# A change to a kernel

A Trainium2 kernel in Tile. Each change is traced through the code before it is run; then its result is given, and at the end why.

## The inputs

From the reference program:

~~~python
D_MODEL = 1024
BATCH = 1
SEQ = 1024
DEPTH = 2
CTX_LEN = 256
GRID_W = 64
Q_BLOCK = 128
ROPE_BASE = 10000.0
EPS = 1e-6
GQA_HEADS = 8
GQA_KV_HEADS = 2
GQA_HEAD_DIM = 64
MLA_HEADS = 8
MLA_Q_RANK = 256
MLA_KV_RANK = 128
MLA_NOPE_DIM = 64
MLA_ROPE_DIM = 32
MLA_V_DIM = 64
ATTN_WIDTH = GQA_HEADS * GQA_HEAD_DIM + MLA_HEADS * MLA_V_DIM
ATTN_SPLITS = (GQA_HEADS * GQA_HEAD_DIM, GQA_KV_HEADS * GQA_HEAD_DIM, GQA_KV_HEADS * GQA_HEAD_DIM,
               MLA_Q_RANK, MLA_KV_RANK, MLA_ROPE_DIM, ATTN_WIDTH)
ATTN_IN = (GQA_HEADS + 2 * GQA_KV_HEADS) * GQA_HEAD_DIM + MLA_Q_RANK + MLA_KV_RANK + MLA_ROPE_DIM + ATTN_WIDTH
HY_WIDTH = D_MODEL
HY_ORDER = 2
HY_SHORT = 3
HY_BANDS = 16
HY_EMB = 1 + 2 * HY_BANDS
HY_FFN = 64
HY_FAST_DECAY = 0.3
HY_SLOW_DECAY = 1.5
HY_DECAY_TARGET = 1e-2
CONV_CH = D_MODEL // 2
CONV_WIDTH = 31
SB_HEADS = 8
SB_HEAD_DIM = 64
SB_WIDTH = SB_HEADS * SB_HEAD_DIM
EV_IN = 2 * CONV_CH + 3 * SB_WIDTH
EV_OUT_IN = CONV_CH + SB_WIDTH
def setup_inputs(seed=0):
    out = dict(first_inputs(seed))
    for name, value in second_inputs(seed + 1).items():
        if name != "x":
            out[name + "_2"] = value
    return out
def setup_inputs(seed=0):
    import zlib
    import numpy as np
    out = dict(_drawn_inputs(seed))
    spreads = {}
    factors = {'attn_q_norm': 5.718,
     'attn_k_norm': 7.489,
     'mla_q_norm': 6.615,
     'hy_conv_b': 17.534,
     'hy_freq': 4.135,
     'ev_dw_b_2': 3.386,
     'ev_ln_b_2': 4.556,
     'ev_q_g_2': 3.668,
     'ev_k_g_2': 5.114,
     'od_rg_b_2': 25.375,
     'od_ig_b_2': 8.0,
     'hy_ffn_b2': 3.209}
    for name, (base, spread) in spreads.items():
        noise = np.random.default_rng([zlib.crc32(name.encode()), seed]).standard_normal(out[name].shape)
        drawn = base * np.exp(spread * noise) if base else spread * noise
        out[name] = __import__('jax').numpy.asarray(drawn.astype(out[name].dtype))
    for name, factor in factors.items():
        out[name] = (out[name] * factor).astype(out[name].dtype)
    return out
~~~

## The kernel

This version passes the check below. Parts that the changes do not touch are left out, as marked.

~~~python
import math
import numpy as np
import concourse.bass as bass
import concourse.tile as tile
from concourse import mybir
F32 = mybir.dt.float32
F32R = mybir.dt.float32r
I32 = mybir.dt.int32
U32 = mybir.dt.uint32
AF = mybir.ActivationFunctionType
ALU = mybir.AluOpType
AX = mybir.AxisListType
PSUM = bass.MemoryType.PSUM
# ... lines 14 to 49 left out
class Kern:
# ... lines 51 to 62 left out
    def mm3(self, ps, wh, wl, xh, xl, first, last):
        nc = self.nc
        nc.tensor.matmul(ps, wh, xh, start=first, stop=False)
        nc.tensor.matmul(ps, wh, xl, start=False, stop=False)
        nc.tensor.matmul(ps, wl, xh, start=False, stop=last)
    def act(self, out, in_, func, **kw):
# ... lines 69 to 84 left out
        self.act_run.append(ins)
# ... lines 86 to 188 left out
    def phase_a(self, first, lat_ab, ctx_ab):
        tc = self.tc
        with tc.tile_pool(name="a_dram", bufs=1, space=DRAM) as dr:
# ... lines 192 to 196 left out
            self._a_project(first, lat_ab, ctx_ab, S)
# ... lines 198 to 228 left out
    def _a_project(self, first, lat_ab, ctx_ab, S):
        tc, nc, a = self.tc, self.nc, self.a
        PARTS = ((0, 512), (512, 512), (T, TC))
        with tc.tile_pool(name="a_h", bufs=1) as hp, tc.tile_pool(name="a_w", bufs=2) as wp:
            hh = hp.tile([P, KT, TK], F32R, name="hh")
            hl = hp.tile([P, KT, TK], F32R, name="hl")
            x0_pool, ps0, xt, r = first
            ps0.release()
            pp = tc.alloc_tile_pool(name="a_ps", bufs=8, space=PSUM)
            with tc.tile_pool(name="a_x", bufs=2) as xp:
# ... lines 239 to 295 left out
            def store(x, dst, off, step, hs, d, pitch, part, rep=1):
                t0, n = part
                hl_ = [tp.tile([P, 512], F32R, name="st" + q, tag="st" + q)[:x.shape[0], :n] for q in "hl"]
# ... lines 299 to 407 left out
    def _a_attend(self, o, S):
        tc, nc = self.tc, self.nc
        NK = TK // P
        with tc.tile_pool(name="at_in", bufs=2) as ip, tc.tile_pool(name="at_w", bufs=2) as wp, \
                tc.tile_pool(name="at_s", bufs=1, space=PSUM) as sp, \
                tc.tile_pool(name="at_t", bufs=3, space=PSUM) as tp, \
                tc.tile_pool(name="at_p", bufs=1, space=PSUM) as pp:
# ... lines 415 to 418 left out
            st = {}
            def load(h):
# ... lines 421 to 436 left out
                else:
# ... lines 438 to 450 left out
                    else:
                        d["kv"] = st[h - 1]["kv"]
# ... lines 453 to 461 left out
                else:
                    d["o"], d["g"] = st[h - 1]["o"], st[h - 1]["g"]
                st[h] = d
            def guess(h, g, j, mx):
                q, k = st[h]["guess"]
# ... lines 467 to 471 left out
            def guess_row(h, g, mx):
# ... lines 473 to 475 left out
                nc.scalar.copy(st[h]["row"][:, g * 512:(g + 1) * 512], r[0:1])
            def main(h, g, kb, acc, ps_o):
                d = st[h]
                ks = slice(kb * P, (kb + 1) * P)
                qs = slice(g * 512, (g + 1) * 512)
                ps = tp.tile([P, 512], F32, name="st", tag="st")
# ... lines 482 to 494 left out
            def finish(h, g, ps_o, accs):
                d = st[h]
# ... lines 497 to 522 left out
            for i, (h, g) in enumerate(todo):
# ... lines 524 to 533 left out
                for kb in range(NK):
                    pend.append(main(h, g, kb, acc, ps_o))
# ... lines 536 to 544 left out
    def out_proj(self, o, w, x, gate_col, x_src=None):
        tc, nc = self.tc, self.nc
        with tc.tile_pool(name="o_x", bufs=1) as xp, tc.tile_pool(name="o_w", bufs=2) as wp, \
                tc.tile_pool(name="o_ps", bufs=4, space=PSUM) as pp:
# ... lines 549 to 598 left out
    def hy_spectra(self, ks, invn):
        tc, nc, a = self.tc, self.nc, self.a
        with tc.tile_pool(name="sp_c", bufs=1) as cp, tc.tile_pool(name="sp_w", bufs=2) as wp, \
                tc.tile_pool(name="sp_ps", bufs=6, space=PSUM) as pp, \
                tc.tile_pool(name="sp_pf", bufs=2, space=PSUM) as pf:
# ... lines 604 to 607 left out
            with tc.tile_pool(name="sp_m", bufs=1) as mp:
# ... lines 609 to 645 left out
            with tc.tile_pool(name="sp_s", bufs=2) as sp:
                gen = None
                for o in range(2):
                    for ch in range(4):
                        sh = [sp.tile([P, 8, 256], F32R, name=f"sd{i}", tag=f"sd{i}") for i in range(4)]
                        sh.append(sp.tile([P, 256], F32, name="skip", tag="skip"))
# ... lines 652 to 659 left out
    def _filters(self, o, ch, sh, invn, const, wp, pf):
# ... lines 661 to 680 left out
        for i in range(4):
# ... lines 682 to 684 left out
            for d in range(2):
# ... lines 686 to 702 left out
                fb.append(f)
# ... lines 704 to 725 left out
                for mat, j in terms:
                    for kr in range(2):
                        self.mm3(ps[:, m], fh[:, kr, mat, ms], fl[:, kr, mat, ms], sh[2 * d][:, j * 2 + kr],
                                 sh[2 * d + 1][:, j * 2 + kr], c == 0, c == n - 1 and not skip)
                        c += 1
                if skip:
                    nc.tensor.matmul(ps[:, m], self.ones1, sh[4], start=False, stop=True)
            next(beside, None)
            self.step()
            return ps.rearrange("p m c -> p (m c)")
        def w(name, bufs=2):
            return wp.tile([P, 512], F32, name=name, tag=name, bufs=bufs)
        TT, GT = nc.vector.tensor_tensor, nc.gpsimd.tensor_tensor
        ADD, SUB = ALU.add, ALU.subtract
        for d in range(2):
            kt = [w("kt", 4) for _ in range(4)]
            c0, c2, s1, s2 = (0, 2, ((1, 1), (3, 3)), ((5, 1), (8, 3))) if d == 0 else \
                (4, 6, ((5, 1), (7, 3)), ((1, 1), (9, 3)))
            p2 = base(d, ((c2, 2),))
            e2 = w("e2", 3)
            nc.scalar.copy(e2, p2)
            p0 = base(d, ((c0, 0),), d == 0)
            u, v, qs = w("ku"), w("kv"), w("kq")
            TT(out=u, in0=p0, in1=e2, op=ADD)
            TT(out=v, in0=p0, in1=e2, op=SUB)
            b = base(d, s1)
            q = base(d, s2)
            nc.scalar.copy(qs, q)
            TT(out=kt[0], in0=b, in1=u, op=ADD)
            TT(out=kt[1], in0=u, in1=b, op=SUB)
            GT(out=kt[2], in0=qs, in1=v, op=ADD if d == 0 else SUB)
            GT(out=kt[3], in0=v, in1=qs, op=SUB if d == 0 else ADD)
            for q in range(4):
                nc.sync.dma_start(ks[o, ch, :, 2 * q + d].rearrange("p m c -> p (m c)"), kt[q])
        for _ in beside:
            pass
    def hy_project(self, x, x_pool, ab, parts):
        tc, nc, a = self.tc, self.nc, self.a
        with tc.tile_pool(name="b_h", bufs=1) as hp, tc.tile_pool(name="b_w", bufs=2) as wp, \
                tc.tile_pool(name="b_ps", bufs=2, space=PSUM) as ps1, \
                tc.tile_pool(name="b_pp", bufs=3, space=PSUM) as pp:
            hh = hp.tile([P, KT, T], F32R, name="hh")
            hl = hp.tile([P, KT, T], F32R, name="hl")
            self.norm_h(x, ab, hh, hl, ps1)
            x_pool.release()
            fwd = self.hy_conv_load()
            tp = tc.alloc_tile_pool(name="b_t", bufs=2)
            for n in range(32):
                self.step(3)
                if n % 2 == 0:
                    wc = self.wload(wp, a["w_hy_in"][:, n * 1024:(n + 2) * 1024], KT, 256)
                ps = pp.tile([P, T], F32, name="pj", tag="pj")
                self.proj_tile(ps, wc, n % 2 * P, hh, hl)
                u = tp.tile([P, T], F32, name="u", tag="u", bufs=4)
                j = n if n < 16 else 16 + (n - 16) // 2
                if n < 16 or n % 2 == 0:
                    cw = [self.vec("hy_conv_w", 24 * i + j) for i in range(3)]
                    nc.scalar.activation(u, ps, AF.Identity, bias=self.vec("hy_conv_b", j), scale=cw[1])
                    nc.vector.scalar_tensor_tensor(out=u[:, 1:], in0=ps[:, :T - 1], scalar=cw[0], in1=u[:, 1:],
                                                   op0=ALU.mult, op1=ALU.add)
                    nc.vector.scalar_tensor_tensor(out=u[:, :T - 1], in0=ps[:, 1:], scalar=cw[2], in1=u[:, :T - 1],
                                                   op0=ALU.mult, op1=ALU.add)
                    if n >= 16:
                        gated = u
                        continue
                else:
                    self.act(u, ps, AF.Silu)
                    nc.gpsimd.tensor_tensor(out=u, in0=u, in1=gated, op=ALU.mult)
                nc.sync.dma_start(parts[j], u)
            tp.release()
        return fwd
    def hy_conv_load(self):
        pool = self.tc.alloc_tile_pool(name="c_c", bufs=1, side="right")
        m = [pool.tile([P, 2, 8, 256], F32R, name="c_f" + q) for q in "hl"]
        for i, t in enumerate(m):
            for h in range(2):
                self.nc.gpsimd.dma_start(t[:, h], self.a["dft_f"][i][:, h, 0:8])
        return pool, m
    def hy_conv(self, fwd, ks, invn, parts, z1, zo):
        tc, nc = self.tc, self.nc
# ... lines 806 to 812 stand in the diff
            gh, gl = [wp.tile([P, 2, 8, 256], F32R, name="c_g" + q, bufs=1) for q in "hl"]
            def w2(name):
                return wp.tile([P, 2, 512], F32, name=name, tag="w", bufs=10)
            def tt(e, out, x, y, op):
                e.tensor_tensor(out=out, in0=x, in1=y, op=op)
                return out
            st = [{"o": o, "q": q, "src": (z1 if o else parts), "y": {}} for o, q in units]
            def load_u(d):
                d["us"] = []
                for c in range(2):
                    u = wp.tile([P, T], F32, name="u", tag="u", bufs=2)
                    nc.sync.dma_start(u, d["src"][d["q"] * 2 + c])
                    d["us"].append(u.rearrange("p (k r j) -> p j k r", k=2, j=4))
            def load_k(d, v):
                k = wp.tile([P, 2, 512], F32, name="kk", tag="kk", bufs=4)
                nc.sync.dma_start(k, ks[d["o"], d["q"], :, 2 * v:2 * v + 2].rearrange("p v m c -> p v (m c)"))
                d.setdefault("k", []).append(k)
            def load_x(d, c):
                ct = d["q"] * 2 + c
                x = wp.tile([P, T], F32, name="part", tag="part", bufs=2)
                nc.sync.dma_start(x, parts[8 * (d["o"] + 1) + ct])
                return x
            def residues(d, i):
                if i == 0:
                    d["uh"] = wp.tile([P, 8, 256], F32R, name="uh", tag="uh", bufs=1)
                    d["ul"] = wp.tile([P, 8, 256], F32R, name="ul", tag="ul", bufs=1)
                ps = pt_p.tile([P, 2, 2, P], F32, name="pt", tag="pt")
                for kr in range(2):
                    for c in range(2):
                        nc.tensor.transpose(ps[:, kr, c], d["us"][c][:, i, kr], self.ident)
                self.split(d["uh"][:, 2 * i:2 * i + 2], d["ul"][:, 2 * i:2 * i + 2],
                           ps.rearrange("p k c n -> p k (c n)"))
            def transform(d, i):
                def base(mat, j):
                    ps = pp.tile([P, 2, 256], F32, name="fb", tag="fb")
                    for m in range(2):
                        ms = slice(m * P, (m + 1) * P)
                        for kr in range(2):
                            self.mm3(ps[:, m], fh[:, kr, mat, ms], fl[:, kr, mat, ms], d["uh"][:, j * 2 + kr],
                                     d["ul"][:, j * 2 + kr], kr == 0, kr == 1)
                    return ps.rearrange("p m c -> p (m c)")
                j0, sine = i // 2, i % 2
                if i == 0:
                    d["X"], d["Y"], d["Z"], d["W"] = [None] * 4
                e = wp.tile([P, 512], F32, name="e", tag="e")
                nc.scalar.copy(e, base(4 * sine + j0 + 2, j0 + 2))
                p0 = base(4 * sine + j0, j0)
                plus = "Y" if j0 else "X"
                if not sine:
                    d[plus] = w2(plus)
                if i in (0, 1):
                    d["ZW"[i]] = w2("ZW"[i])
                tt(V, d[plus][:, sine], p0, e, ADD)
                if i == 1:
                    tt(V, d["W"][:, 1], e, p0, SUB)
                else:
                    tt(V, d["W"][:, 0] if sine else d["Z"][:, j0], p0, e, SUB)
            def spread(d, i):
                x, y = ("X", "Y") if i == 0 else ("Z", "W")
                x, y = d[x], d[y]
                s = w2("us")
                tt(V, s, x, y, ADD)
                tt(G if i else V, y, x, y, SUB)
                d.setdefault("u", []).extend((s, y))
            def product(d, v, e):
                u, k = d["u"][v], d["k"][v]
                t, y = w2("t"), w2("y")
                tt(e, t, u, k, MUL)
                tt(e, u, u, k[:, ::-1], MUL)
                tt(e, y[:, 0], t[:, 0], t[:, 1], SUB)
                tt(e, y[:, 1], u[:, 0], u[:, 1], ADD)
                d["y"][v] = y
            def gather(d, i):
                y0, y1 = d["y"][2 * i], d["y"][2 * i + 1]
                if i == 0:
                    d["ae"] = tt(V, w2("ae"), y0, y1, ADD)
                    d["bf"] = tt(G, y1, y0, y1, SUB)
                else:
                    d["ch"], d["gd"] = w2("ch"), w2("gd")
                    tt(V, d["ch"][:, 0], y0[:, 0], y1[:, 0], ADD)
                    tt(V, d["ch"][:, 1], y0[:, 1], y1[:, 1], SUB)
                    tt(G, d["gd"][:, 0], y0[:, 1], y1[:, 1], ADD)
                    tt(V, d["gd"][:, 1], y0[:, 0], y1[:, 0], SUB)
            PAIRS = (("ae", "ch", ADD, (0, 6)), ("bf", "gd", ADD, (1, 5)), ("ae", "ch", SUB, (2, 4)),
                     ("bf", "gd", SUB, (3, 7)))
            def merge(d, i):
                if i == 0:
                    d["ph"] = wp.tile([P, 8, 512], F32R, name="ph", tag="ph", bufs=1)
                    d["pl"] = wp.tile([P, 8, 512], F32R, name="pl", tag="pl", bufs=1)
                x, y, op, (r0, r1) = PAIRS[i]
                t = tt(G if i == 1 else V, w2("pq") if i < 2 else d[y], d[x], d[y], op)
                step = r1 - r0
                hi, lo = [q[:, r0:r1 + (1 if step > 0 else -1):step] for q in (d["ph"], d["pl"])]
                nc.scalar.copy(hi, t)
                return lambda: tt(G if i == 1 else V, lo, t, hi.bitcast(F32), SUB)
            def inverse(d, c, h):
                if h == 0:
                    d.setdefault("xy", []).append((wp.tile([P, T], F32, name="yo", tag="yo", bufs=2), load_x(d, c)))
                py = py_p.tile([P, 2, 256], F32, name="py", tag="py")
                for j in range(2):
                    k = 0
                    for m in range(2):
                        for i in range(2):
                            r = i * 4 + h * 2 + j
                            cs = slice(m * 256 + c * P, m * 256 + (c + 1) * P)
                            self.mm3(py[:, j], d["ph"][:, r, cs], d["pl"][:, r, cs], gh[:, m, r], gl[:, m, r],
                                     k == 0, k == 3)
                            k += 1
                return py
            def output(d, c, h, py):
                ct = d["q"] * 2 + c
                y, x = [t.rearrange("p (r j) -> p j r", j=4)[:, 2 * h:2 * h + 2] for t in d["xy"][c]]
                nc.vector.scalar_tensor_tensor(out=y, in0=py, scalar=invn[:, d["o"] * 8 + ct:d["o"] * 8 + ct + 1],
                                               in1=x, op0=MUL, op1=MUL)
# ... lines 927 to 958 stand in the diff
                if s == 0:
                    for i, t in enumerate((gh, gl)):
# ... lines 961 to 974 stand in the diff
        with tc.tile_pool(name="e_h", bufs=1) as hp, tc.tile_pool(name="e_w", bufs=2) as wp, \
                tc.tile_pool(name="e_ps", bufs=2, space=PSUM) as ps1, \
                tc.tile_pool(name="e_pp", bufs=3, space=PSUM) as pp:
            hh = hp.tile([P, KT, T], F32R, name="hh")
            hl = hp.tile([P, KT, T], F32R, name="hl")
            self.norm_h(x, ab, hh, hl, ps1)
            x_pool.release()
            tp = tc.alloc_tile_pool(name="e_t", bufs=2)
            U = T + 30
            wc = None
            for n in range(4):
                ps = []
                for g in range(2):
                    wc = self.wload(wp, a["w_ev_in"][:, (n * 2 + g) * 1024:(n * 2 + g + 1) * 1024], KT, P)
                    p = pp.tile([P, T], F32, name="pj", tag="pj")
                    self.proj_tile(p, wc, 0, hh, hl)
                    ps.append(p)
                sg = tp.tile([P, T], F32, name="sg", tag="sg", bufs=1)
                self.act(sg, ps[1], AF.Sigmoid)
                u = tp.tile([P, U], F32, name="u", tag="u")
                nc.vector.memset(u[:, 0:30], 0.0)
                nc.vector.tensor_tensor(out=u[:, 30:], in0=ps[0], in1=sg, op=ALU.mult)
                acc = o[:, n]
                nc.scalar.activation(acc, u[:, 30:], AF.Identity, bias=self.vec("ev_dw_b", n),
                                     scale=self.vec("ev_dw_w", 30 * 4 + n))
                accp = tp.tile([P, T], F32, name="accp", tag="accp", bufs=1)
                first = True
                for j in range(30):
                    src = u[:, j:j + T]
                    wcol = self.vec("ev_dw_w", j * 4 + n)
                    if j % 3 == 2:
                        t = tp.tile([P, T], F32, name="ct", tag="ct")
                        nc.scalar.mul(accp if first else t, src, wcol)
                        if not first:
                            nc.gpsimd.tensor_tensor(out=accp, in0=accp, in1=t, op=ALU.add)
                        first = False
                    else:
                        nc.vector.scalar_tensor_tensor(out=acc, in0=src, scalar=wcol, in1=acc, op0=ALU.mult,
                                                       op1=ALU.add)
                nc.gpsimd.tensor_tensor(out=acc, in0=acc, in1=accp, op=ALU.add)
            for n in range(8):
                if n % 2 == 0:
                    wc = self.wload(wp, a["w_ev_in"][:, (8 + n) * 1024:(10 + n) * 1024], KT, 256)
                ps = pp.tile([P, T], F32, name="pj", tag="pj")
                self.proj_tile(ps, wc, n % 2 * P, hh, hl)
                for t in (0, 512):
                    r = self.norm_rstd([ps[:, t:t + 512]], self.blk64, tp, ps1, 512)
                    x = tp.tile([P, 512], F32, name="y", tag="y")
                    nc.vector.scalar_tensor_tensor(out=x, in0=ps[:, t:t + 512],
                                                   scalar=self.evq8 if n < 4 else self.vec("ev_k_g"), in1=r,
                                                   op0=ALU.mult, op1=ALU.mult)
                    hi = tp.tile([P, 512], F32R, name="sth", tag="sth")
                    lo = tp.tile([P, 512], F32R, name="stl", tag="stl")
                    self.split(hi, lo, x)
                    dst = S["eq"] if n < 4 else S["ek"]
                    for i, q in enumerate((hi, lo)):
                        nc.gpsimd.dma_start(
                            ap_of(dst, (n % 4) * 2 * P * T + i * 64 * T + t, [[P * T, 2], [T, 64], [1, 512]]), q)
            for c in range(2):
                wc = self.wload(wp, a["w_ev_in"][:, (16 + 2 * c) * 1024:(18 + 2 * c) * 1024], KT, 256)
                for b in range(8):
                    ps = ps1.tile([P, 512], F32, name="mm", tag="mm")[:, :256]
                    bs = slice(b * P, (b + 1) * P)
                    for k in range(KT):
                        self.mm3(ps, hh[:, k, bs], hl[:, k, bs], wc[0][:, k], wc[1][:, k], k == 0, k == KT - 1)
                    t = tp.tile([P, 4, 2, 64], F32R, name="vhl", tag="vhl")
                    src = ps.rearrange("p (h e) -> p h e", e=64)
                    nc.scalar.copy(t[:, :, 0], src)
                    nc.vector.tensor_tensor(out=t[:, :, 1], in0=src, in1=t[:, :, 0].bitcast(F32), op=ALU.subtract)
                    nc.gpsimd.dma_start(S["ev"][4 * c:4 * c + 4, :, b, :].rearrange("h p e -> p h e"),
                                        t.rearrange("p h a e -> p h (a e)"))
            tp.release()
    def ev_norm(self, o):
        tc, nc = self.tc, self.nc
        with tc.tile_pool(name="n_t", bufs=2) as tp, tc.tile_pool(name="n_ps", bufs=2, space=PSUM) as pp:
            for t in (0, 512):
                ts = slice(t, t + 512)
                s = [tp.tile([P, 512], F32, name="s", tag=f"s{i}") for i in range(2)]
                nc.gpsimd.tensor_tensor(out=s[0], in0=o[:, 0, ts], in1=o[:, 1, ts], op=ALU.add)
                nc.vector.tensor_tensor(out=s[1], in0=o[:, 2, ts], in1=o[:, 3, ts], op=ALU.add)
# ... lines 1055 to 1064 left out
    def ev_attend(self, o, S):
        tc, nc, a = self.tc, self.nc, self.a
        with tc.tile_pool(name="s_in", bufs=2) as ip, tc.tile_pool(name="s_w", bufs=2) as wp, \
                tc.tile_pool(name="s_z", bufs=2, space=PSUM) as zp, \
                tc.tile_pool(name="s_t", bufs=2, space=PSUM) as tp, \
                tc.tile_pool(name="s_o", bufs=2, space=PSUM) as pp:
            mask = ip.tile([P, P], F32, name="mask", bufs=1)
            nc.sync.dma_start(mask, a["triu"])
            st = {}
            def load(h):
# ... lines 1075 to 1082 left out
                st[h] = d
            def weights(h, j):
                d = st[h]
# ... lines 1086 to 1102 left out
            def pair(h, g, ws):
                d = st[h]
                ps_o = pp.tile([P, 256], F32, name="po", tag="po")
                nk = 2 * g + 2
                for c in range(0, nk, 2):
                    pt = tp.tile([P, 2, 2, P], F32, name="pt", tag="pt")
                    last = c + 2 == nk
                    for b in range(2):
                        for j in range(2):
                            if last and b == 1 and j == 0:
# ... lines 1113 to 1116 left out
                    if last:
# ... lines 1118 to 1121 left out
                    for b in range(2):
                        q0 = P if last and b == 1 else 0
                        for x, t in enumerate((th, tl)):
                            nc.tensor.matmul(ps_o[:, q0:], d["v"][:, c + b], t[:, b, q0:],
                                             start=c == 0 and b == 0 and x == 0, stop=last and b == 1 and x == 1)
# ... lines 1127 to 1139 left out
    def od_mixer(self, x, x_pool, ab, o):
        tc, nc, a = self.tc, self.nc, self.a
        with tc.tile_pool(name="d_h", bufs=1) as hp, tc.tile_pool(name="d_w", bufs=2) as wp, \
                tc.tile_pool(name="d_ps", bufs=2, space=PSUM) as ps1, \
                tc.tile_pool(name="d_pp", bufs=3, space=PSUM) as pp:
# ... lines 1145 to 1150 left out
            for n in range(8):
# ... lines 1152 to 1171 left out
                for g in range(2):
# ... lines 1173 to 1177 left out
                    gt.append(r)
# ... lines 1179 to 1217 left out
    def moe_clear(self, M):
        with self.tc.tile_pool(name="m_z", bufs=1) as zp:
# ... lines 1220 to 1223 left out
    def _moe_route(self, x, x_pool, ab, M, rt):
        tc, nc, a = self.tc, self.nc, self.a
        V = nc.vector
# ... lines 1227 to 1231 left out
        with tc.tile_pool(name="r_c", bufs=1) as cp, tc.tile_pool(name="r_t", bufs=2) as tp, \
                tc.tile_pool(name="r_ps", bufs=2, space=PSUM) as pp, \
                tc.tile_pool(name="r_pt", bufs=2, space=PSUM) as pt_p:
# ... lines 1235 to 1410 left out
    def _moe_blocks(self, layer, R, M):
        tc, nc, a = self.tc, self.nc, self.a
        SP = (mybir.EngineType.SP,)
        with tc.tile_pool(name="k_w", bufs=8) as wp, tc.tile_pool(name="k_t", bufs=2) as tp, \
                tc.tile_pool(name="k_ph", bufs=3, space=PSUM) as ph, \
                tc.tile_pool(name="k_pg", bufs=1, space=PSUM) as pg, \
                tc.tile_pool(name="k_pt", bufs=1, space=PSUM) as pt_p, \
                tc.tile_pool(name="k_py", bufs=1, space=PSUM) as py:
            def weights(e):
                out = []
                for n in ("w1", "w3", "w2"):
                    src = a["ex_" + n][layer][bass.ds(e, 1)].rearrange("o p c -> (o p) c")
                    k = 4 if n != "w2" else 2
                    for half in range(2):
# ... lines 1425 to 1431 left out
                        for q in range(k):
                            out.append([t.rearrange("p (k c) -> p k c", k=k)[:, q] for t in (hi, lo)])
# ... lines 1434 to 1445 left out
            def block(w, x, dst):
                hs = []
                for i in range(2):
# ... lines 1449 to 1451 left out
                    hs.append(p)
# ... lines 1453 to 1462 left out
                y = py.tile([P, D], F32, name="y", tag="y")
# ... lines 1464 to 1488 left out
    def _moe_combine(self, x, gate_col, R, M):
        tc, nc = self.tc, self.nc
        with tc.tile_pool(name="f_t", bufs=2) as tp, tc.tile_pool(name="f_ps", bufs=4, space=PSUM) as pp:
            for h in range(2):
                acc = []
                for j in range(4 * h, 4 * h + 4):
                    y = []
                    for i in range(2):
# ... lines 1497 to 1500 left out
                        y.append(t)
# ... lines 1502 to 1505 left out
                    acc.append(s)
# ... lines 1507 to 1519 left out
    def final_norm(self, x):
        nc = self.nc
        with self.tc.tile_pool(name="fn_t", bufs=2) as pool, \
                self.tc.tile_pool(name="fn_ps", bufs=2, space=PSUM) as pp:
# ... lines 1524 to 1528 left out
    def program(self, out):
        tc, nc, a = self.tc, self.nc, self.a
        with tc.tile_pool(name="const", bufs=1) as cp, tc.tile_pool(name="dram", bufs=1, space=DRAM) as dr:
# ... lines 1532 to 1548 left out
            first = self.a_prefetch()
# ... lines 1550 to 1552 left out
            o, o_pool = self.phase_a(first, lat, ctx)
            x, xp = self.x_tile()
            with tc.tile_pool(name="mod", bufs=1) as mp:
# ... lines 1556 to 1561 left out
            with tc.tile_pool(name="mod", bufs=1) as mp:
# ... lines 1563 to 1570 left out
            with tc.tile_pool(name="o", bufs=1) as op:
# ... lines 1572 to 1576 left out
            for l in range(2):
                mm, mb = m[f"s{l}"], f"mod_b{l}"
                self.to_dram(x, res[1])
                with tc.tile_pool(name="o", bufs=1) as op:
# ... lines 1581 to 1597 left out
def pack_w(w, chunks):
    k = w.shape[0] // P
    out, o = [], 0
    for c in chunks:
        out.append(w[:, o:o + c].reshape(k, P, c).transpose(1, 0, 2).reshape(P, k * c))
# ... lines 1603 to 1625 left out
def hyena_consts():
# ... lines 1627 to 1637 left out
    for fn in (np.cos, np.sin):
        for j in range(4):
            ang = ((2 * f[None, :] + 1) * (4 * r[:, None] + j)) % 4096
            mats.append(fn(np.pi * ang / 2048.0))
# ... lines 1642 to 1758 left out
~~~

## The check

Each version is built for the chip and then run in the instruction-level simulator with its race detector on. The run must end, and the outputs must be finite and agree with the reference within bounds. A version can fail by a data race, a semaphore race, a deadlock, NaN or inf, wrong values, a read of memory that it has not written, or a refusal by the build. The simulator fills memory that was never written with NaN and refuses most reads of bytes that still belong to an earlier tile. Tile gives a tile its slot at its first write; tiles of one tag take their slots in the order in which the code first writes them, while other ready work may be reordered; a deadlock over slots is found when the kernel is built.

## Change 1, to the kernel above

~~~diff
--- before.py
+++ after.py
@@ -806,7 +806,7 @@
         f_pool, (fh, fl) = fwd
         V, G = nc.vector, nc.gpsimd
         ADD, SUB, MUL = ALU.add, ALU.subtract, ALU.mult
-        units = ((0, 0), (0, 1), (0, 2), (1, 0), (0, 3), (1, 1), (1, 2), (1, 3))
+        units = [(o, q) for o in range(2) for q in range(4)]
         with tc.tile_pool(name="c_w", bufs=2) as wp, tc.tile_pool(name="c_p4", bufs=4, space=PSUM) as pp, \
                 tc.tile_pool(name="c_pt", bufs=2, space=PSUM) as pt_p, \
                 tc.tile_pool(name="c_py", bufs=2, space=PSUM) as py_p:
@@ -927,32 +927,16 @@
                 if h:
                     nc.sync.dma_start((zo if d["o"] else z1)[ct], d["xy"][c][0])
             n = len(st)
-            load_u(st[0])
-            for s in range(n + 2):
-                first = st[s] if s < n else None
+            for s in range(-1, n + 2):
+                after = st[s + 1] if s + 1 < n else None
+                first = st[s] if 0 <= s < n else None
                 mid = st[s - 1] if 1 <= s <= n else None
                 last = st[s - 2] if s >= 2 else None
-                py = []
+                if after:
+                    load_u(after)
                 if mid:
                     product(mid, 0, V)
                     product(mid, 1, G)
-                if first:
-                    residues(first, 0)
-                for i in range(4):
-                    if first and i < 3:
-                        residues(first, i + 1)
-                    if last:
-                        py.append(inverse(last, i // 2, i % 2))
-                    if last and i:
-                        output(last, (i - 1) // 2, (i - 1) % 2, py[i - 1])
-                if mid:
-                    product(mid, 2, V)
-                    product(mid, 3, G)
-                    gather(mid, 0)
-                if last:
-                    output(last, 1, 1, py[3])
-                if s + 1 < n:
-                    load_u(st[s + 1])
                 for i in range(4 if first else 0):
                     transform(first, i)
                     load_k(first, i)
@@ -961,14 +945,25 @@
                         for h in range(2):
                             nc.gpsimd.dma_start(t[:, h], self.a["dft_i"][i][:, h])
                 if mid:
-                    gather(mid, 1)
-                trail = [merge(mid, i) for i in (0, 2, 1)] if mid else []
+                    product(mid, 2, V)
+                    product(mid, 3, G)
+                    gather(mid, 0)
                 for i in range(2 if first else 0):
                     spread(first, i)
+                if last:
+                    py = []
+                    for i in range(4):
+                        py.append(inverse(last, i // 2, i % 2))
+                        if i:
+                            output(last, (i - 1) // 2, (i - 1) % 2, py[i - 1])
+                    output(last, 1, 1, py[3])
                 if mid:
-                    trail.append(merge(mid, 3))
-                for t in trail:
-                    t()
+                    gather(mid, 1)
+                    trail = [merge(mid, i) for i in (0, 2, 1, 3)]
+                    for t in trail:
+                        t()
+                for i in range(4 if after else 0):
+                    residues(after, i)
         f_pool.release()
     def ev_mixer(self, x, x_pool, ab, o, S):
         tc, nc, a = self.tc, self.nc, self.a
~~~

### Trace

1. Hunks in order.
 - `units`: the sequence becomes (0,0)…(0,3),(1,0)…(1,3). This touches the order of `z1`, `zo`, `parts` and `ks` accesses.
 - Loop head: `s` runs -1…9, `after = st[s+1]` is added, and `load_u(after)` moves to the top (tag `u`, 2 slots).
 - Residues leave the front of the trip, and so do `inverse`/`output`. Products 2 and 3 and `gather(mid, 0)` move behind the transform and `load_k` loop (tags `w` 10, `kk` 4).
 - Tail: `spread`, then `inverse`/`output` of `last` (PSUM `py` 2, `yo` 2, `part` 2), then `gather(mid, 1)` and merges 0,2,1,3 with their trail (`ph`/`pl` 1), then `residues(after, i)` (`uh`/`ul` 1, PSUM `pt` 2).

2. Loop bounds, n = 8.
 - s=-1: `after`=st[0]; the others are None. `load_u` and four `residues` run.
 - s=0: `first`=st[0], `after`=st[1], and `if s == 0:` loads `gh`, `gl`.
 - s=2: `last`=st[0], the first use of `gh`/`gl`.
 - s=7: `after` is None because 8 < 8 fails. `first`=st[7], `mid`=st[6], `last`=st[5].
 - s=8: `mid`=st[7]. s=9: only `last`=st[7].
 The guard `0 <= s < n` keeps st[-1] from being taken as `first`. Each unit gets residues, transform, products and inverse exactly once, in that order.

3. Is `z1` written before it is read? Unit 4+q = (1,q) is loaded as `after` at s=3+q, at the top. Unit q = (0,q) is `last` at s=q+2, and there `nc.sync.dma_start(... z1[ct], ...)` runs with h=1 for both c. Unit 4 loads at s=3 and its source was stored at s=2. Unit 7 loads at s=6 and its source was stored at s=5. Each store precedes its load by one trip, with the same ct = 2q+c. The Trainium skill says that two DMAs through one engine are not ordered, so a semaphore is needed. Tile emits it from the tracked RAW on the tensor. The `zo` stores begin at unit 4, after all four o=0 units have had their loads, and no `parts` or `z1` index is missing. Closed.

4. Tag `u`, 2 slots: `load_u(after)` at s writes two tiles. The former two were last read by `nc.tensor.transpose(... d["us"][c] ...)` in the residues at the end of s-1. The readers precede the new write in code. At s=-1 the load and its readers are in one trip. Closed.

5. Tag `uh`/`ul`, 1 slot: at s, `transform(first)` reads unit s's tile. At the end of s, `residues(after, 0)` makes unit s+1's tile. All matmuls on the old tile stand earlier. Transform of st[0] at s=0 reads bytes split at s=-1, with i=0…3 covering indices 0…7. Every one of the eight indices is written first: `2 * i:2 * i + 2`. Closed.

6. Tag `kk`, 4 slots. At trip s, `product(mid, 0/1)` free mid's k[0] and k[1]. Then `load_k(first, 0..3)` runs. Loads 0 and 1 get those slots. Load 2 needs the slot of mid's k[2], whose last reader `product(mid, 2, V)` now stands after it in the code. Question: a cycle?
 - Load 2 waits for product(mid,2).
 - product(mid,2) needs mid's u[2] (spread in trip s-1), mid's k[2] (loaded in trip s-1) and two `w` slots.
 - The `w` tag orders it behind first's X, Z, W, Y. Those need `uh`/`ul`, `fh`/`fl`, `pp`, `e` and `w` slots, never a `kk` load of this trip.
 - The load is on the sync queue; the products are on V and G. No sync DMA issued after load 2 is an input of product(mid,2). Even a sync queue held at load 2 leaves V and G free.
 Load 3 likewise waits for product(mid,3) on G. So the wait has an exit so long as the ten `w` slots suffice, which must be counted next. The release is attached to the accessors, and other ready work may pass the waiting load.

7. Tag `w`, 10 slots, middle trip.
 - Start: mid's u0…u3 (sum, Y, sum, W) = 4.
 - product 0: t,y → 6, then t and u0 go → 4. product 1: the same, 4 (y0,y1,u2,u3).
 - transform: X,Z (i=0), W (i=1), Y (i=2) → 8.
 - product 2: t,y → 10, then 8. product 3: its t,y wait for product 2's t and u2 → 10, then 8.
 - gather 0: `ae` → 9; `bf` is in place in y1, y0 goes → 8.
 - spread 0: s → 9, X goes → 8. spread 1: s → 9, Z goes → 8.
 - gather 1: `ch`,`gd` → 10, y2,y3 go → 8.
 - merge 0: pq → 9. merge 2 is in place in `ch`; `ae` goes → 8. merge 1: pq → 9. merge 3 is in place in `gd`; `bf` goes → 8.
 - Trail: pq, ch, pq, gd go → 4.
 The peak is exactly 10. Every freeing access stands before the write that needs the slot, with no dependence on a blocked `kk` load. This closes step 6 too: product(mid,2) always obtains its two slots. First trips (s=0: 4 live, 5 in spread) and last (s=8: no `first`, peak 6) are lower.

8. `ph`/`pl`, 1 slot: `merge(mid, 0)` allocates in trip s after `inverse(last, …)` has read the previous pair. At s=1 there is no `last`. The `lo` parts are written by the trail before any `inverse` of the next trip. Row sets (0,6),(2,4),(1,5),(3,7) cover 0…7. `merge` 2 rewrites `ch` only after merge 0 read it; merge 3 rewrites `gd` only after merge 1 read it. The lambdas bind locals of separate `merge` calls, so no late binding mixes them. Closed.

9. PSUM: `py` has 2 slots; py[0], py[1], output 0, py[2], output 1, py[3], output 2, output 3. Each third tile finds its predecessor's reader earlier. `pt` 2 and `fb` 4 are consumed in place by `split` and by V/ACT. Pools total 4+2+2 one-bank tiles, unchanged: 8 banks. The Trainium skill says that engines meeting in one bank × quadrant collide, and Tile serialises same-bank pairs of two engines in a tensor and gives live tensors separate banks. Closed.

10. `yo` and `part`, 2 each: unit s-2 takes two of each per trip. The earlier unit's readers (`output`, the store DMA) stand in the previous trip. Values: `load_x` uses `8 * (o + 1) + ct`, and `invn` uses o*8+ct, both taken from the unit itself, so reordering moves no index. No operand, engine or dtype is new.

11. Weighing: the riskiest change is `load_k(first, 2)` before `product(mid, 2, V)` on four `kk` slots. The product depends on no later `kk` load or sync DMA, and its `w` slots fit at exactly 10, so the wait ends. The `z1` order is closed by one whole trip of distance. What remains is a doubt about how the builder treats a slot wait whose releasing reader comes later in the code. The forecast is a pass.

Verdict before the run: it passes the check (chance of passing: 83 in 100).

### Result

The version passed the check.

## Why change 1 passed

A near version produced NaN or inf:

~~~text
NonfiniteError: z1_120 has 131072 nan elements, 100%
~~~

From that version to this one:

~~~diff
--- before.py
+++ after.py
@@ -807,5 +807,5 @@
         V, G = nc.vector, nc.gpsimd
         ADD, SUB, MUL = ALU.add, ALU.subtract, ALU.mult
-        units = ((0, 0), (0, 1), (0, 2), (1, 0), (0, 3), (1, 1), (1, 2), (1, 3))
+        units = [(o, q) for o in range(2) for q in range(4)]
         with tc.tile_pool(name="c_w", bufs=2) as wp, tc.tile_pool(name="c_p4", bufs=4, space=PSUM) as pp, \
                 tc.tile_pool(name="c_pt", bufs=2, space=PSUM) as pt_p, \
~~~

The place most easily broken is the `z1` round trip. `if after: load_u(after)` now stands at the top of a trip, while the store `nc.sync.dma_start((zo if d["o"] else z1)[ct], d["xy"][c][0])` in `output` runs later in the trip, under `if last:`. Tile's dependencies follow code order, so a load placed ahead of the store cannot wait for it; this is the deciding rule.

With `units = [(o, q) for o in range(2) for q in range(4)]`, (1,q) is unit 4+q and loads at s=3+q. Its source (0,q) is unit q and is stored at s=q+2, one trip earlier.

The near version kept the tuple with (1,0) at index 3 and (0,3) at index 4. There (1,0) loads at s=2, above the store of (0,0) in that same trip. Likewise (1,3), index 7, loads at s=6, above the store of (0,3). It read DRAM never written, which the simulator fills with NaN. The message's 131072 elements equal one [128, 1024] tile of `z1`; the first faulty pair is likely (0,0) with (1,0), as the message names no unit.

The kernel before the change has the same tuple. It was safe because `load_u(st[s + 1])` stood after `output(last, 1, 1, py[3])`.

On a chip. No chip run of this version is shown, and a pass in the simulator leaves that open.

The trace in hindsight. The forecast was right. Step 3 decided it: loads at s=3+q, stores at s=q+2. Recounted, unit 4 loads at s=3 after a store at s=2, and unit 7 at s=6 after s=5. The step 7 tally also holds: peak 10 of 10 `w` slots in a middle trip, 5 at s=0, 6 at s=8. Step 9 is right at eight one-bank tiles.



Step 6 leans in part on an assumption that a `kk` load waiting for its slot lets `product(mid, 2, V)`, later in code, proceed. The pass settles that for the build, and with it the doubt kept in step 11. Steps 5 and 9 take it that `self.split`, whose body is left out, reads the PSUM tile and fills both outputs, and step 3 takes it that `z1`, whose allocation is left out, is tracked by Tile; the change touches neither.

To carry over. When a software-pipelined loop moves a load to the top of its trip, recompute for each work item the trip of the store that feeds it and require that store earlier in code order; the unit sequence and the load position must be checked together.
